# Block size of the per-level squares matmuls in the bidirectional HGRN2 scan

A Trainium2 kernel in Tile, reviewed for correctness before it was run.

## The reference

~~~python
import math
import jax
import jax.numpy as jnp
from jax import lax
import numpy as np
D_MODEL = 1024
BATCH = 1
SEQ = 1024
DEPTH = 1
MIX_WIDTH = D_MODEL
PLE_DIM = 256
DA_WIDTH = MIX_WIDTH // 2
DA_HEADS = 4
DA_V_DIM = DA_WIDTH // DA_HEADS
DA_HEAD_DIM = DA_V_DIM // 2
ROT_DIM = DA_HEAD_DIM // 4
ROPE_THETA = 500000.0
Q_BLOCK = 128
HG_WIDTH = MIX_WIDTH - DA_WIDTH
HG_HEADS = 4
HG_KEY_DIM = HG_WIDTH // HG_HEADS
HG_VAL_DIM = HG_WIDTH // HG_HEADS
CHUNK = 64
D_FF = 2816
CONV_WIDTH = 3
EPS = 1e-6
IN_SPLIT_SIZES = (
    DA_HEADS * 2 * DA_HEAD_DIM,
    DA_HEADS * 2 * DA_HEAD_DIM,
    DA_HEADS * DA_V_DIM,
    HG_HEADS * HG_KEY_DIM,
    HG_HEADS * HG_KEY_DIM,
    HG_HEADS * HG_KEY_DIM,
    HG_HEADS * HG_VAL_DIM,
    HG_HEADS * HG_VAL_DIM,
)
IN_COLS = sum(IN_SPLIT_SIZES)
IN_SPLIT_POINTS = tuple(int(c) for c in np.cumsum(IN_SPLIT_SIZES)[:-1])
kernel_name = "hybrid_diffattn_hgrn2_convglu_encoder"
def rmsnorm(x, g, eps=EPS):
    xf = x.astype(jnp.float32)
    y = xf * lax.rsqrt(jnp.mean(xf * xf, axis=-1, keepdims=True) + eps)
    return (y * g.astype(jnp.float32)).astype(x.dtype)
def partial_rotary(t, positions):
    half = ROT_DIM // 2
    inv_freq = ROPE_THETA ** (-jnp.arange(half, dtype=jnp.float32) / half)
    ang = positions.astype(jnp.float32)[..., None] * inv_freq
    cos = jnp.cos(ang)[:, :, None, None, :]
    sin = jnp.sin(ang)[:, :, None, None, :]
    tr = t[..., :ROT_DIM].astype(jnp.float32)
    x1, x2 = tr[..., :half], tr[..., half:]
    rot = jnp.concatenate([x1 * cos - x2 * sin, x2 * cos + x1 * sin], axis=-1)
    return jnp.concatenate([rot.astype(t.dtype), t[..., ROT_DIM:]], axis=-1)
def diff_attention(q, k, v, lam_q1, lam_k1, lam_q2, lam_k2, subln_g, lambda_init):
    B, S = q.shape[0], q.shape[1]
    f32 = jnp.float32
    lam = (jnp.exp(jnp.sum(lam_q1.astype(f32) * lam_k1.astype(f32)))
           - jnp.exp(jnp.sum(lam_q2.astype(f32) * lam_k2.astype(f32))) + lambda_init)
    scale = DA_HEAD_DIM ** -0.5
    qb = (q * scale).reshape(B, S // Q_BLOCK, Q_BLOCK, DA_HEADS, 2, DA_HEAD_DIM)
    qb = qb.transpose(1, 0, 2, 3, 4, 5)
    def block(qblk):
        s = jnp.einsum('bqhmd,bkhmd->bhmqk', qblk, k, preferred_element_type=f32)
        a = jax.nn.softmax(s, axis=-1)
        w = a[:, :, 0] - lam * a[:, :, 1]
        return jnp.einsum('bhqk,bkhe->bqhe', w.astype(v.dtype), v)
    o = lax.map(block, qb)
    o = o.transpose(1, 0, 2, 3, 4).reshape(B, S, DA_HEADS, DA_V_DIM)
    o = rmsnorm(o, subln_g) * (1.0 - lambda_init)
    return o.reshape(B, S, DA_HEADS * DA_V_DIM)
def _to_chunks(t):
    z, b, s, h, e = t.shape
    return t.reshape(z, b, s // CHUNK, CHUNK, h, e).transpose(2, 0, 1, 4, 3, 5)
def hgrn2_bidirectional(q, zf, zb, v, g, lb_gamma, norm_g, layer):
    B, S = q.shape[0], q.shape[1]
    f32 = jnp.float32
    H, dk, dv = HG_HEADS, HG_KEY_DIM, HG_VAL_DIM
    lb_all = jnp.cumsum(jax.nn.softmax(lb_gamma.astype(f32), axis=1), axis=1)
    lb = lb_all[:, layer].reshape(2, 1, 1, H, dk)
    q4 = q.reshape(B, S, H, dk).astype(f32)
    v4 = v.reshape(B, S, H, dv).astype(f32)
    z = jnp.stack([zf.reshape(B, S, H, dk), zb.reshape(B, S, H, dk)[:, ::-1]], 0).astype(f32)
    log_f = jnp.log(lb + (1.0 - lb) * jax.nn.sigmoid(z))
    k_in = (1.0 - lb) * jax.nn.sigmoid(-z)
    qd = jnp.stack([q4, q4[:, ::-1]], 0)
    vd = jnp.stack([v4, v4[:, ::-1]], 0)
    xs = (_to_chunks(qd), _to_chunks(k_in), _to_chunks(vd), _to_chunks(log_f))
    tri = jnp.tril(jnp.ones((CHUNK, CHUNK), dtype=bool))[:, :, None]
    def step(state, inp):
        qc, kc, vc, gc = inp
        bcum = jnp.cumsum(gc, axis=-2)
        b_last = bcum[..., -1:, :]
        o_inter = jnp.einsum('zbhtk,zbhkv->zbhtv', qc * jnp.exp(bcum), state)
        diff = bcum[..., :, None, :] - bcum[..., None, :, :]
        decay = jnp.exp(jnp.where(tri, diff, -jnp.inf))
        attn = jnp.einsum('zbhtk,zbhtsk->zbhts', qc, decay * kc[..., None, :, :])
        o_intra = jnp.einsum('zbhts,zbhsv->zbhtv', attn, vc)
        k_dec = kc * jnp.exp(b_last - bcum)
        new_state = (jnp.exp(b_last[..., 0, :])[..., None] * state
                     + jnp.einsum('zbhsk,zbhsv->zbhkv', k_dec, vc))
        return new_state, o_inter + o_intra
    state0 = jnp.zeros((2, B, H, dk, dv), f32)
    _, ys = lax.scan(step, state0, xs)
    ys = ys.transpose(1, 2, 0, 4, 3, 5).reshape(2, B, S, H, dv)
    o = ys[0] + ys[1][:, ::-1]
    o = rmsnorm(o, norm_g) * jax.nn.silu(g.reshape(B, S, H, dv).astype(f32))
    return o.reshape(B, S, H * dv).astype(q.dtype)
def conv_glu(h, w_gate, w_up, conv_w, conv_b, w_down):
    S = h.shape[1]
    a = h @ w_gate
    u = h @ w_up
    pad = CONV_WIDTH // 2
    ap = jnp.pad(a, ((0, 0), (pad, pad), (0, 0)))
    c = conv_b
    for j in range(CONV_WIDTH):
        c = c + ap[:, j:j + S] * conv_w[j]
    return (jax.nn.gelu(c, approximate=False) * u) @ w_down
def setup_inputs(seed: int = 0) -> dict:
    key = jax.random.key(seed)
    ks = jax.random.split(key, 24)
    f32 = jnp.float32
    def nrm(k, shape, scale):
        return jax.random.normal(k, shape, f32) * scale
    def gain(k, shape):
        return 1.0 + 0.05 * jax.random.normal(k, shape, f32)
    x = nrm(ks[0], (BATCH, SEQ, D_MODEL), 1.0)
    p = nrm(ks[1], (DEPTH, BATCH, SEQ, PLE_DIM), 1.0)
    offsets = jax.random.randint(ks[2], (BATCH, 1), 0, 1024, dtype=jnp.int32)
    positions = offsets + jnp.arange(SEQ, dtype=jnp.int32)[None, :]
    return {
        "x": x,
        "p": p,
        "positions": positions,
        "norm_mix_g": gain(ks[3], (DEPTH, D_MODEL)),
        "w_in": nrm(ks[4], (DEPTH, D_MODEL, IN_COLS), D_MODEL ** -0.5),
        "lam_q1": nrm(ks[5], (DEPTH, DA_HEAD_DIM), 0.1),
        "lam_k1": nrm(ks[6], (DEPTH, DA_HEAD_DIM), 0.1),
        "lam_q2": nrm(ks[7], (DEPTH, DA_HEAD_DIM), 0.1),
        "lam_k2": nrm(ks[8], (DEPTH, DA_HEAD_DIM), 0.1),
        "da_subln_g": gain(ks[9], (DEPTH, DA_V_DIM)),
        "hg_lb_gamma": gain(ks[10], (2, DEPTH + 1, HG_HEADS * HG_KEY_DIM)),
        "hg_norm_g": gain(ks[11], (DEPTH, HG_VAL_DIM)),
        "w_out": nrm(ks[12], (DEPTH, MIX_WIDTH, D_MODEL), MIX_WIDTH ** -0.5),
        "norm_ffn_g": gain(ks[13], (DEPTH, D_MODEL)),
        "w_ffn_gate": nrm(ks[14], (DEPTH, D_MODEL, D_FF), D_MODEL ** -0.5),
        "w_ffn_up": nrm(ks[15], (DEPTH, D_MODEL, D_FF), D_MODEL ** -0.5),
        "ffn_conv_w": nrm(ks[16], (DEPTH, CONV_WIDTH, D_FF), CONV_WIDTH ** -0.5),
        "ffn_conv_b": nrm(ks[17], (DEPTH, D_FF), 0.02),
        "w_ffn_down": nrm(ks[18], (DEPTH, D_FF, D_MODEL), D_FF ** -0.5),
        "norm_ple_g": gain(ks[19], (DEPTH, D_MODEL)),
        "w_ple": nrm(ks[20], (DEPTH, PLE_DIM, D_MODEL), PLE_DIM ** -0.5),
        "w_ple_gate": nrm(ks[21], (DEPTH, D_MODEL, D_MODEL), D_MODEL ** -0.5),
        "final_norm_g": gain(ks[22], (D_MODEL,)),
    }
def reference(x, p, positions, norm_mix_g, w_in, lam_q1, lam_k1, lam_q2, lam_k2,
              da_subln_g, hg_lb_gamma, hg_norm_g, w_out, norm_ffn_g, w_ffn_gate,
              w_ffn_up, ffn_conv_w, ffn_conv_b, w_ffn_down, norm_ple_g, w_ple,
              w_ple_gate, final_norm_g):
    B, S = x.shape[0], x.shape[1]
    for i in range(DEPTH):
        h = rmsnorm(x, norm_mix_g[i])
        proj = h @ w_in[i]
        da_q, da_k, da_v, hg_q, hg_zf, hg_zb, hg_v, hg_g = jnp.split(proj, IN_SPLIT_POINTS, axis=-1)
        da_q = partial_rotary(da_q.reshape(B, S, DA_HEADS, 2, DA_HEAD_DIM), positions)
        da_k = partial_rotary(da_k.reshape(B, S, DA_HEADS, 2, DA_HEAD_DIM), positions)
        da_v = da_v.reshape(B, S, DA_HEADS, DA_V_DIM)
        lambda_init = 0.8 - 0.6 * math.exp(-0.3 * i)
        o_da = diff_attention(da_q, da_k, da_v, lam_q1[i], lam_k1[i], lam_q2[i], lam_k2[i],
                              da_subln_g[i], lambda_init)
        o_hg = hgrn2_bidirectional(hg_q, hg_zf, hg_zb, hg_v, hg_g, hg_lb_gamma, hg_norm_g[i], i)
        x = x + jnp.concatenate([o_da, o_hg], axis=-1) @ w_out[i]
        x = x + conv_glu(rmsnorm(x, norm_ffn_g[i]), w_ffn_gate[i], w_ffn_up[i],
                         ffn_conv_w[i], ffn_conv_b[i], w_ffn_down[i])
        gate = jax.nn.sigmoid(rmsnorm(x, norm_ple_g[i]) @ w_ple_gate[i])
        x = x + (p[i] @ w_ple[i]) * gate
    return rmsnorm(x, final_norm_g)
_drawn_inputs = setup_inputs
def setup_inputs(seed=0):
    import zlib
    import numpy as np
    out = dict(_drawn_inputs(seed))
    spreads = {}
    factors = {'lam_q1': 64.0,
     'lam_k2': 3.056,
     'hg_lb_gamma': 3.796,
     'hg_norm_g': 2.912,
     'ffn_conv_b': 6.298,
     'norm_ple_g': 24.345,
     'da_subln_g': 2.764}
    for name, (base, spread) in spreads.items():
        noise = np.random.default_rng([zlib.crc32(name.encode()), seed]).standard_normal(out[name].shape)
        drawn = base * np.exp(spread * noise) if base else spread * noise
        out[name] = jnp.asarray(drawn.astype(out[name].dtype))
    for name, factor in factors.items():
        out[name] = (out[name] * factor).astype(out[name].dtype)
    return out
~~~

## The kernel before

This version passed the check below.

Parts that the change does not touch are left out, as marked.

~~~python
from contextlib import ExitStack, nullcontext
import numpy as np
import concourse.bass as bass
from concourse import mybir
F32 = mybir.dt.float32
F32R = mybir.dt.float32r
I32 = mybir.dt.int32
U8 = mybir.dt.uint8
AF = mybir.ActivationFunctionType
ALU = mybir.AluOpType
AX = mybir.AxisListType
PSUM = bass.MemoryType.PSUM
P = 128
S = 1024
D = 1024
NS = S // P
EPS = 1e-6
LAMBDA_INIT = 0.2
TAIL = "tail"
BLOCKS = ("a11", "a12", "a22", "s3", "s1", "s4", "s2", "a21")
SYNC = mybir.DependencyInfo(mybir.DependencyClass.Sync, mybir.DependencyReason.DATA)
D_FF = 2816
NF = D_FF // P
MAGIC = 12582912.0
SPILLED = (0, 1, 2, 4, 5, 6)
_PI_DIGITS = "3.14159265358979323846264338327950288419716939937510582097494459230781640628620899"
# ... lines 27 to 36 left out
def _constants():
# ... lines 38 to 48 left out
    return cst, msk
def vw(ap, dims, off=0):
    return bass.AP(ap.tensor, ap.offset + off, [list(ap.ap[0])] + [list(d) for d in dims])
def f32(ap):
    return ap.bitcast(F32)
class Net:
    def __init__(self, ctx, tc, t):
# ... lines 56 to 59 left out
        g = self.g = ctx.enter_context(tc.tile_pool(name="g", bufs=1))
        self.psD = ctx.enter_context(tc.tile_pool(name="psD", bufs=2, space=PSUM))
        self.psB = ctx.enter_context(tc.tile_pool(name="psB", bufs=2, space=PSUM))
        self.psE = ctx.enter_context(tc.tile_pool(name="psE", bufs=4, space=PSUM))
        self.psS = ctx.enter_context(tc.tile_pool(name="psS", bufs=2, space=PSUM))
        self.pool_d = ctx.enter_context(tc.tile_pool(name="d", bufs=9))
        self.pool_w = ctx.enter_context(tc.tile_pool(name="w", bufs=6))
        self.pool_raw = ctx.enter_context(tc.tile_pool(name="raw", bufs=3))
        self.pool_c = ctx.enter_context(tc.tile_pool(name="c", bufs=15))
        self.pool_s = ctx.enter_context(tc.tile_pool(name="s", bufs=4))
        pool_dram = ctx.enter_context(tc.tile_pool(name="dram", bufs=1, space=bass.MemoryType.DRAM))
        self.xd = [pool_dram.tile([P, D], F32, name=f"xd{i}") for i in range(NS)]
        self.od = [pool_dram.tile([P, S], F32, name=f"od{i}") for i in range(8)]
        self.ed = [pool_dram.tile([P, D], F32, name=f"ed{i}") for i in range(NS)]
        self.md = [pool_dram.tile([P, 8, 512], F32, name=f"md{i}") for i in range(NF // 2)]
# ... lines 75 to 77 left out
    def d(self, shape, dt=F32, name="d"):
        return self.pool_d.tile([P] + shape, dt, tag="d", name=self.n(name))
    def w(self, shape, name="w"):
        return self.pool_w.tile([P] + shape, F32R, tag="w", name=self.n(name))
    def raw(self, shape):
        return self.pool_raw.tile([P] + shape, F32, tag="raw", name=self.n("raw"))
    def full(self, pool, tag, shape, dt, name, **kw):
        t = pool.tile([P, 1024], dt, tag=tag, name=self.n(name), **kw)
# ... lines 86 to 96 left out
    def small(self, k, tag="sm", dt=F32, bufs=4):
        return self.pool_s.tile([P, k], dt, tag=f"{tag}{k}", name=self.n(tag), bufs=bufs)
    def D(self):
        return self.psD.tile([P, 512], F32, tag="D", name=self.n("D"))
    def B(self):
        return self.psB.tile([P, 1024], F32, tag="B", name=self.n("B"))
    def Sm(self):
        return self.psS.tile([P, 512], F32, tag="S", name=self.n("S"))
# ... lines 105 to 178 left out
    def setup(self):
        nc, t, g = self.nc, self.t, self.g
        cst = g.tile([P, 136], F32, name="cst")
# ... lines 182 to 190 left out
    def setup2(self):
        nc, t, g = self.nc, self.t, self.g
        self.msk = g.tile([P, 8, P], U8, name="msk")
# ... lines 194 to 206 left out
        cols = self.cols = g.tile([P, P], F32, name="cols")
        nc.vector.tensor_copy(cols, ps[:, 0:128])
        self.cw = lambda j, f: cols[:, j * 22 + f: j * 22 + f + 1]
        self.cb = lambda f: cols[:, 66 + f: 67 + f]
        self.norm_g = cols[:, 105:106]
        self.ple_g = lambda k: cols[:, 106 + k:107 + k]
        self.subln = g.tile([P, 1], F32, name="subln")
        nc.vector.tensor_scalar(self.subln, cols[:, 104:105], 1.0 - LAMBDA_INIT, None, ALU.mult)
# ... lines 215 to 220 left out
        nc.vector.tensor_tensor(out=e1, in0=gam[:, :, 1, :], in1=mx, op=ALU.subtract)
        nc.scalar.activation(e0, e0, AF.Exp)
        nc.scalar.activation(e1, e1, AF.Exp)
        nc.vector.tensor_tensor(out=e1, in0=e0, in1=e1, op=ALU.add)
        nc.vector.reciprocal(e1, e1)
        self.lb = g.tile([P, 2, 4], F32, name="lb")
        self.lb1 = g.tile([P, 2, 4], F32, name="lb1")
        nc.vector.tensor_tensor(out=self.lb, in0=e0, in1=e1, op=ALU.mult)
        nc.vector.tensor_scalar(self.lb1, self.lb, -1.0, 1.0, ALU.mult, ALU.add)
        lam = self.c([4, 64])
        for i, nm in enumerate(("lam_q1", "lam_k1", "lam_q2", "lam_k2")):
            nc.sync.dma_start(out=lam[:, i, :], in_=t[nm].to_broadcast([P, 64]))
        nc.vector.tensor_tensor(out=lam[:, 0, :], in0=lam[:, 0, :], in1=lam[:, 1, :], op=ALU.mult)
        nc.vector.tensor_tensor(out=lam[:, 2, :], in0=lam[:, 2, :], in1=lam[:, 3, :], op=ALU.mult)
        ls = self.small(2, "lam")
        nc.vector.tensor_reduce(ls, vw(lam, [[128, 2], [1, 64]]), AX.X, ALU.add)
        nc.scalar.activation(ls, ls, AF.Exp)
        self.nlam = g.tile([P, 1], F32, name="nlam")
        nc.vector.tensor_tensor(out=self.nlam, in0=ls[:, 1:2], in1=ls[:, 0:1], op=ALU.subtract)
        nc.vector.tensor_scalar(self.nlam, self.nlam, -LAMBDA_INIT, None, ALU.add)
    def setup_rotary(self):
        nc, t, g = self.nc, self.t, self.g
        v = nc.vector
        wk = self.c([1024])
        pi = self.c([P], I32)
        pf = wk[:, 512:640]
        nc.gpsimd.memset(pf, 0.0)
        nc.sync.dma_start(out=pi[0:8, :], in_=t["positions"].rearrange("o (t p) -> (o t) p", p=P))
        v.tensor_copy(pf[0:8, :], pi[0:8, :])
        ps = self.Sm()
        nc.tensor.transpose(ps[:, 0:128], pf, self.ident)
        pos = wk[:, 640:648]
        v.tensor_copy(pos, ps[:, 0:8])
        cnt = [0]
        def T():
            cnt[0] += 64
            return wk[:, cnt[0] - 64:cnt[0]]
        def rnd(dst, src):
            v.tensor_scalar(dst, src, MAGIC, MAGIC, ALU.add, ALU.subtract)
        ang, a, r, acc, sml, q = T(), T(), T(), T(), T(), T()
        v.tensor_tensor(out=ang.rearrange("p (t f) -> p t f", t=8), in0=vw(pos, [[1, 8], [0, 8]]),
                        in1=vw(self.invf, [[0, 8], [1, 8]]), op=ALU.mult)
        inv2pi = float(np.float32(0.15915494309189535))
        first = True
        for e in (22, 11, 0):
            c1, c2, c3 = _turn_parts(2 ** e)
            v.tensor_scalar(a, ang, 2.0 ** -e, MAGIC, ALU.mult, ALU.add)
            v.tensor_scalar(a, a, MAGIC, None, ALU.subtract)
            v.scalar_tensor_tensor(ang, a, -(2.0 ** e), ang, ALU.mult, ALU.add)
            v.tensor_scalar(r, a, c1, None, ALU.mult)
            rnd(q, r)
            v.tensor_tensor(out=r, in0=r, in1=q, op=ALU.subtract)
            if first:
                v.tensor_copy(acc, r)
                v.tensor_scalar(sml, a, c3, None, ALU.mult)
            else:
                v.tensor_tensor(out=acc, in0=acc, in1=r, op=ALU.add)
                v.scalar_tensor_tensor(sml, a, c3, sml, ALU.mult, ALU.add)
            v.scalar_tensor_tensor(sml, a, c2, sml, ALU.mult, ALU.add)
            first = False
        v.scalar_tensor_tensor(sml, ang, inv2pi, sml, ALU.mult, ALU.add)
        rnd(q, acc)
        v.tensor_tensor(out=acc, in0=acc, in1=q, op=ALU.subtract)
        v.tensor_tensor(out=acc, in0=acc, in1=sml, op=ALU.add)
        self.rot = []
        for shift, nm in ((0.25, "cos16"), (0.0, "sin16")):
            v.tensor_scalar(r, acc, shift, None, ALU.add)
            rnd(q, r)
            v.tensor_tensor(out=r, in0=r, in1=q, op=ALU.subtract)
            v.tensor_scalar(r, r, 6.283185307179586, 3.1415925, ALU.mult, ALU.min)
            v.tensor_scalar(r, r, -3.1415925, None, ALU.max)
            tab = g.tile([P, 8, 2, 8], F32, name=nm)
            rv = r.rearrange("p (t f) -> p t f", t=8)
            for j in range(2):
                nc.scalar.activation(tab[:, :, j, :], rv, AF.Sin)
            self.rot.append(tab)
    def first_norm(self):
        nc = self.nc
        self.hT = self.new_hT()
        x = self.t["x"]
        xts = []
        def load(n):
            for s in range(len(xts), min(n, NS)):
                xts.append(self.c2([1024], name="x"))
                self.load(out=xts[s], in_=x[0, s * P:(s + 1) * P, :])
        for n in (1, 2, 4):
            load(n)
            yield 0.0
        for s in range(NS):
            with self.tc.high_priority(offset=200):
                self.norm_tile(xts[s], self.gb, "n1", xts[s], self.B())
                self.put_hT(self.hT, xts[s], s)
            if s % 2:
                load(s + 7)
            yield 1.0
    def wcols(self, w, c0, n=128):
        hi, lo = self.w([8, n]), self.w([8, n])
        raw = self.raw([8, n])
        self.load(out=raw, in_=w[:, c0:c0 + n].rearrange("(k p) c -> p k c", p=P), free=True)
        self.split_into(hi, lo, raw, self.nc.gpsimd)
        return hi, lo
    def wpair(self, w, ca, cb, mk=None, first_eng=None):
        out = []
        for kg in range(2):
            mk = mk or (lambda: self.w([4, 256]))
            hi, lo = mk(), mk()
            raw = self.raw([4, 256])
            for j, c0 in enumerate((ca, cb)):
                self.load(out=raw[:, :, j * 128:(j + 1) * 128],
                                       in_=w[kg * 512:(kg + 1) * 512, c0:c0 + 128].rearrange("(k p) c -> p k c", p=P), free=True)
            self.split_into(hi, lo, raw, self.nc.gpsimd if kg or first_eng is None else first_eng)
            out += [(hi[:, k, :], lo[:, k, :]) for k in range(4)]
        return out
    def wrows(self, w, r0, c0, nk, mk=None, lo_eng=None):
        out = []
        for kp in range(0, nk, 2):
            mk = mk or (lambda: self.w([2, 512]))
            hi, lo = mk(), mk()
            raw = self.raw([2, 512])
            self.load(out=raw, in_=w[r0 + kp * P:r0 + (kp + 2) * P, c0:c0 + 512].rearrange("(k p) c -> p k c", p=P))
            self.split_into(hi, lo, raw, lo_eng or self.nc.gpsimd)
            out += [(hi[:, k, :], lo[:, k, :]) for k in range(2)]
        return out
    def hg_in(self, h, st):
        t = {}
        def cols(i, name):
            hi, lo = self.wcols(self.t["w_in"][0], 1536 + 512 * i + h * 128)
            yield
            dst = t[i] = self.c([1024], name=name)
            for half in range(2):
                ps = self.D()
                self.mm3(ps, [((hi[:, k, :], lo[:, k, :]), self.hT_r(self.hT, k, half)) for k in range(8)])
                self.nc.vector.tensor_copy(dst[:, half * 512:half * 512 + 512], ps)
                yield 5.2
            if i == 2:
                self.hg_gates(h, t, st)
        return [cols(0, "q"), cols(1, "F"), cols(2, "F")]
    def hg_gates(self, h, t, st):
        nc = self.nc
        q, F = t[0], [t[1], t[2]]
        K = [self.c([1024], name="K") for _ in range(2)]
        for z in range(2):
            nc.scalar.activation(K[z], F[z], AF.Sigmoid, scale=-1.0)
            nc.scalar.activation(F[z], F[z], AF.Sigmoid)
        for z in range(2):
            nc.vector.tensor_scalar(K[z], K[z], self.lb1[:, z, h:h + 1], None, ALU.mult)
            nc.vector.tensor_scalar(F[z], F[z], self.lb1[:, z, h:h + 1], self.lb[:, z, h:h + 1], ALU.mult, ALU.add)
        st.extend([K, F, q])
    def hg_in_v(self, h, st):
        nc, w, hT = self.nc, self.t["w_in"][0], self.hT
        wp = self.wpair(w, 3072 + h * 128, 3584 + h * 128)
        yield
        v, gs = self.c([8, 128], name="v"), self.c([8, 128], name="gs")
        for s2 in range(4):
            ps = self.D()
            for j in range(2):
                s = s2 * 2 + j
                self.mm3(ps[:, j * 256:(j + 1) * 256], [(self.hT_l(hT, k, s), wp[k]) for k in range(8)])
            pv = ps.rearrange("p (j z c) -> p j z c", j=2, z=2)
            o2 = slice(2 * s2, 2 * s2 + 2)
            nc.scalar.activation(v[:, o2, :], pv[:, :, 0, :], AF.Copy)
            nc.scalar.activation(gs[:, o2, :], pv[:, :, 1, :], AF.Copy)
            yield 5.2
        sg = self.c([8, 128], name="sg")
        nc.scalar.activation(sg, gs, AF.Sigmoid)
        nc.gpsimd.tensor_tensor(out=gs, in0=gs, in1=sg, op=ALU.mult)
        st.extend([v, gs])
    def squares(self, ps, x, y, n, off=False):
        for c in range(8):
            for b in range(128 // n):
                o = c * 128 + b * n
                t = o + (n if b == 0 else -n) if off else o
                self.nc.tensor.matmul(ps[b * n:(b + 1) * n, t:t + n], x[:, o:o + n], y(t, n), start=True, stop=True)
    def hgrn(self, h, st):
        nc = self.nc
        K, F, q = st[:3]
        kd = self.c2([1024], name="kd")
        nc.gpsimd.tensor_tensor(out=kd, in0=K[0], in1=K[1], op=ALU.add)
        Y = self.pool_d.tile([P, 2, 1024], F32, tag="Y", name=self.n("Y"), bufs=1)
        for z in range(2):
            nc.vector.tensor_tensor(out=Y[:, 1 - z, :], in0=F[z], in1=q, op=ALU.mult)
        A = self.c2([8, 128], name="A")
        ps = self.B()
        self.squares(ps, kd, lambda o, n: q[:, o:o + n], 64)
        pc = ps.rearrange("p (c t) -> p c t", c=8)
        for b in range(128 // 64):
            pb = slice(b * 64, b * 64 + 64)
            nc.vector.tensor_tensor(out=A[pb, :, pb], in0=pc[pb, :, pb],
                                    in1=vw(self.ident, [[0, 8], [1, 64]], b * 64)[pb], op=ALU.mult)
        yield 3.0
        for l in range(7):
            hh = 1 << l
            n = 1024 // hh
            nb = 512 // hh
            ps = self.B()
            X = self.c2([1024], name="X")
            for z in range(2):
                nc.scalar.activation(vw(X, [[2 * hh, nb], [1, hh]], z * hh), vw(K[z], [[2 * hh, nb], [1, hh]], z * hh),
                                     AF.Copy)
            if l < 6:
                self.squares(ps, X, lambda o, n: vw(Y, [[2 * hh, n // (2 * hh)], [1024 + hh, 2], [1, hh]], o), 64)
            else:
                self.squares(ps, X, lambda o, n: Y[:, o // 64 % 2, o:o + n], 64, True)
            kf = vw(K[0], [[2 * hh, nb], [1, hh]])
            nc.vector.tensor_tensor(out=kf, in0=kf, in1=vw(F[0], [[2, nb], [0, hh]], 1), op=ALU.mult)
            kb = vw(K[1], [[2 * hh, nb], [1, hh]], hh)
            nc.gpsimd.tensor_tensor(out=kb, in0=kb, in1=vw(F[1], [[2, nb], [0, hh]]), op=ALU.mult)
            yf = vw(Y, [[2 * hh, nb], [1, hh]], 1024 + hh)
            nc.vector.tensor_tensor(out=yf, in0=yf, in1=vw(F[0], [[2, nb], [0, hh]]), op=ALU.mult)
            yb = vw(Y, [[2 * hh, nb], [1, hh]])
            nc.vector.tensor_tensor(out=yb, in0=yb, in1=vw(F[1], [[2, nb], [0, hh]], 1), op=ALU.mult)
            for z in range(2):
                nc.gpsimd.tensor_tensor(out=F[z][:, 0:n // 2], in0=vw(F[z], [[2, n // 2]]),
                                        in1=vw(F[z], [[2, n // 2]], 1), op=ALU.mult)
            for b in range(2):
                pb, o = slice(b * 64, b * 64 + 64), (b if l < 6 else 1 - b) * 64
                to, frm = A[pb, :, o:o + 64], ps.rearrange("p (c t) -> p c t", c=8)[pb, :, o:o + 64]
                if l < 6:
                    nc.vector.copy_predicated(to, vw(self.msk, [[0, 8], [1, 64]], l * 128 + o)[pb], frm)
                else:
                    nc.vector.tensor_copy(to, frm)
            yield 4.0
        dec = self.small(16, "dec")
        for z in range(2):
            nc.vector.tensor_copy(dec[:, z * 8:z * 8 + 8], F[z][:, 0:8])
        yield "v"
        v, gs = st[3:]
        St, kvs = [self.c2([8, 128], name="St") for _ in range(2)], []
        for z in range(2):
            ps = self.B()
            KT = self.c2([8, 128], name="KT")
            for c in range(z, z + 7):
                nc.tensor.transpose(ps[:, c * 128:(c + 1) * 128], K[z][:, c * 128:(c + 1) * 128], self.ident)
            nc.scalar.activation(KT[:, z:z + 7, :],
                                 ps[:, z * 128:(z + 7) * 128].rearrange("p (c t) -> p c t", c=7), AF.Copy)
            kvs.append(self.B())
            for c in range(z, z + 7):
                nc.tensor.matmul(kvs[z][:, c * 128:(c + 1) * 128], KT[:, c, :], v[:, c, :], start=True, stop=True)
            yield 3.5
        for i in range(7):
            for z in range(2):
                c, to = (i, i + 1) if z == 0 else (7 - i, 6 - i)
                kvc = kvs[z][:, c * 128:(c + 1) * 128]
                if i == 0:
                    nc.vector.tensor_copy(St[z][:, to, :], kvc)
                else:
                    nc.vector.scalar_tensor_tensor(St[z][:, to, :], St[z][:, c, :], dec[:, z * 8 + c:z * 8 + c + 1],
                                                   kvc, ALU.mult, ALU.add)
        yield 4.0
        po = self.B()
        for c in range(8):
            sl = slice(c * 128, c * 128 + 128)
            nc.tensor.matmul(po[:, sl], A[:, c, :], v[:, c, :], start=True, stop=False)
            if c > 0:
                nc.tensor.matmul(po[:, sl], Y[:, 1, sl], St[0][:, c, :], start=False, stop=(c == 7))
            if c < 7:
                nc.tensor.matmul(po[:, sl], Y[:, 0, sl], St[1][:, c, :], start=False, stop=True)
        yield 5.0
        o = self.c2([8, 128], name="o")
        sq = self.c2([8, 128], name="sq")
        oT = self.oT[4 + h] = (self.c2 if 4 + h in SPILLED else self.c)([1024], name="oT")
        pov = po.rearrange("p (c t) -> p c t", c=8)
        halves = [slice(0, 4), slice(4, 8)]
        rs = []
        for hs in halves:
            nc.scalar.activation(sq[:, hs, :], pov[:, hs, :], AF.Square)
            nc.vector.tensor_tensor(out=o[:, hs, :], in0=pov[:, hs, :], in1=gs[:, hs, :], op=ALU.mult)
            ssq = self.small(4, "hgq")
            nc.vector.tensor_reduce(ssq, sq[:, hs, :], AX.X, ALU.add)
            nc.vector.tensor_scalar(ssq, ssq, -0.5 / 128, -0.5 * EPS, ALU.mult, ALU.add)
            rs.append(self.rsq(ssq, 4, "hg"))
        for i, hs in enumerate(halves):
            nc.vector.tensor_tensor(out=o[:, hs, :], in0=o[:, hs, :], in1=vw(rs[i], [[1, 4], [0, 128]]), op=ALU.mult)
        yield 8.0
        yield TAIL
        for half in range(2):
            ps = self.Sm()
            for j in range(4):
                nc.tensor.transpose(ps[:, j * 128:(j + 1) * 128], o[:, half * 4 + j, :], self.ident)
            nc.scalar.activation(oT[:, half * 512:half * 512 + 512], ps, AF.Copy, scale=self.norm_g)
        yield 0.9
        self.spill(4 + h)
    def da_v(self, hp, out):
        nc, w = self.nc, self.t["w_in"][0]
        wp = self.wpair(w, 1024 + hp * 256, 1024 + hp * 256 + 128)
        yield
        v = [self.c([8, 128], name="v") for _ in range(2)]
        for s2 in range(4):
            ps = self.D()
            for j in range(2):
                s = s2 * 2 + j
                self.mm3(ps[:, j * 256:(j + 1) * 256], [(self.hT_l(self.hT, k, s), wp[k]) for k in range(8)])
            pv = ps.rearrange("p (j z c) -> p j z c", j=2, z=2)
            for z in range(2):
                nc.scalar.activation(v[z][:, 2 * s2:2 * s2 + 2, :], pv[:, :, z, :], AF.Copy)
            yield 5.2
        out[2 * hp:2 * hp + 2] = v
    def da_qk(self, h, out, mk=None):
        nc, w = self.nc, self.t["w_in"][0]
        wp = self.wpair(w, h * 128, 512 + h * 128, mk, self.nc.gpsimd if mk is None else self.nc.vector)
        yield
        qk = [self.c([4, 2, 128], name="qk") for _ in range(2)]
        for s2 in range(4):
            ps = self.D()
            for j in range(2):
                s = s2 * 2 + j
                self.mm3(ps[:, j * 256:(j + 1) * 256], [(self.hT_l(self.hT, k, s), wp[k]) for k in range(8)])
            pv = ps.rearrange("p (s z c) -> p s z c", s=2, z=2)
            o = slice(2 * (s2 % 2), 2 * (s2 % 2) + 2)
            nc.scalar.activation(qk[s2 // 2][:, o, 0, :], pv[:, :, 0, :], AF.Copy, scale=0.125)
            nc.scalar.activation(qk[s2 // 2][:, o, 1, :], pv[:, :, 1, :], AF.Copy)
            yield 5.2
        tmp = self.c([2, 2, 4, 4, 16])
        for half in range(2):
            t = qk[half]
            X = vw(t, [[256, 4], [64, 4], [1, 16]])
            tm = tmp[:, half]
            for i in range(2):
                nc.gpsimd.tensor_tensor(out=tm[:, i], in0=X, in1=vw(self.rot[i], [[16, 4], [0, 4], [1, 16]], half * 64),
                                        op=ALU.mult)
            nc.vector.tensor_tensor(out=vw(t, [[256, 4], [64, 4], [1, 8]]), in0=tm[:, 0, :, :, 0:8],
                                    in1=tm[:, 1, :, :, 8:16], op=ALU.subtract)
            nc.vector.tensor_tensor(out=vw(t, [[256, 4], [64, 4], [1, 8]], 8), in0=tm[:, 0, :, :, 8:16],
                                    in1=tm[:, 1, :, :, 0:8], op=ALU.add)
        yield "late"
        for z in range(2):
            hi, lo = self.c([1024], F32R, "qkT"), self.c([1024], F32R, "qkT")
            for half in range(2):
                ps = self.D() if mk is None else self.Sm()
                for j in range(4):
                    nc.tensor.transpose(ps[:, j * 128:(j + 1) * 128], qk[half][:, j, z, :], self.ident)
                sl = slice(half * 512, half * 512 + 512)
                self.split_into(hi[:, sl], lo[:, sl], ps)
            out.append((hi, lo))
        yield 1.8
    def attn(self, h, qkT, v):
        nc = self.nc
        qs, ks = qkT
        oT = self.oT[h] = (self.c2 if h in SPILLED else self.c)([1024], name="oT")
        ws, halves = {}, {}
        def score(qt):
            half, j = qt // 4, qt % 4
            if j == 0:
                halves[half] = (self.c2([4, 128], name="o"), self.small(4, "atq"), self.small(4, "ats"))
            s0 = halves[half][2][:, j:j + 1]
            s1 = self.small(1, "at1")
            nm = self.small(2, "atm")
            e = []
            scs = [self.B() for _ in range(2)]
            qq = slice(qt * 128, qt * 128 + 128)
            mm = None
            for n in range(2):
                kk = slice(n * 512, n * 512 + 512)
                for j, (a, b) in enumerate(((0, 0), (0, 1), (1, 0))):
                    for m in (1, 0):
                        pr = slice(m * 64, m * 64 + 64)
                        with self.after(mm), self.tc.high_priority(offset=200):
                            first = mm is None
                            mm = nc.tensor.matmul(scs[m][:, kk], qs[a][pr, qq], ks[b][pr, kk], start=j == 0, stop=j == 2).ins
                        if first and self.last_exp is not None:
                            self.tc.add_manual_dep(mm, self.last_exp.name, SYNC, reason="both maps at once")
            for m in range(2):
                sc = scs[m]
                nc.vector.tensor_reduce(nm[:, m:m + 1], sc, AX.X, ALU.max, negate=True)
                em = self.c2([1024], name="e")
                self.last_exp = nc.scalar.activation(em, sc, AF.Exp, bias=nm[:, m:m + 1],
                                                     accum_out=(s0 if m == 0 else s1)).ins
                e.append(em)
            cf = self.small(1, "atc")
            nc.vector.reciprocal(cf, s1)
            nc.vector.tensor_scalar(cf, cf, s0, self.nlam, ALU.mult, ALU.mult)
            nc.vector.scalar_tensor_tensor(e[0], e[1], cf, e[0], ALU.mult, ALU.add)
            ws[qt] = e[0]
        def av(qt):
            half, j = qt // 4, qt % 4
            o, ssq, _ = halves[half]
            e = ws.pop(qt)
            wT = self.c2([8, 128], name="wT")
            for kk in range(2):
                ps = self.Sm()
                for i in range(4):
                    k = kk * 4 + i
                    nc.tensor.transpose(ps[:, i * 128:(i + 1) * 128], e[:, k * 128:(k + 1) * 128], self.ident)
                nc.scalar.activation(wT[:, kk * 4:kk * 4 + 4, :].rearrange("p k q -> p (k q)"), ps, AF.Copy)
            po = self.Sm()
            for k in range(8):
                nc.tensor.matmul(po[:, 0:128], wT[:, k, :], v[:, k, :], start=(k == 0), stop=(k == 7))
            nc.scalar.activation(o[:, j, :], po[:, 0:128], AF.Square, accum_out=ssq[:, j:j + 1])
            nc.scalar.activation(o[:, j, :], po[:, 0:128], AF.Copy)
        def fin_norm(half):
            o, ssq, s0 = halves[half]
            v4 = self.small(4, "atv")
            nc.vector.scalar_tensor_tensor(v4, s0, -0.5 * EPS, s0, ALU.mult, ALU.mult)
            nc.vector.scalar_tensor_tensor(v4, ssq, -0.5 / 128, v4, ALU.mult, ALU.add)
            r = self.rsq(v4, 4, "at")
            nc.gpsimd.tensor_tensor(out=o, in0=o, in1=vw(r, [[1, 4], [0, 128]]), op=ALU.mult)
        def fin_tr(half):
            o = halves[half][0]
            ps = self.Sm()
            for j in range(4):
                nc.tensor.transpose(ps[:, j * 128:(j + 1) * 128], o[:, j, :], self.ident)
# ... lines 622 to 681 left out
    def w2(self, shape, dt=F32R):
        return self.pool_w2.tile([P] + shape, dt, tag="w2", name=self.n("w2"))
    def ct(self, shape, dt=F32, name="ct"):
        return self.pool_ct.tile([P] + shape, dt, tag="ct", name=self.n(name))
    def wf(self, shape):
        return self.pool_w.tile([P] + shape, F32, tag="w", name=self.n("wf"))
    def out_b(self):
        nc = self.nc
        gb = self.gb_load("norm_ffn_g", self.wf([1024]))
        wps = [self.wout(512, 0, lo_eng=nc.vector),
               self.wout(512, 1, lambda: self.w2([2, 512]))]
        sp = None
        self.T = {}
        wg, wu = self.t["w_ffn_gate"][0], self.t["w_ffn_up"][0]
        mkr = lambda: self.raw([4, 256])
        self.ahead = []
        self.pin = None
        for s in range(NS):
# ... lines 700 to 714 left out
            if s == 7:
                raws = self.s_raw(wu, 0, lambda: self.c([4, 256]))
            if s:
                self.put_T(self.xr[s - 1], s - 1)
# ... lines 719 to 727 left out
        u = self.unit(wg, 1, self.banks_ds, None, self.gate_done(1), True,
                      self.s_raw(wg, 256, lambda: self.w2([4, 256], F32)))
        next(u)
        next(u)
# ... lines 732 to 886 left out
    def banks_b(self):
        return [self.psE.tile([P, 512], F32, tag="E", name=self.n("E")) for _ in range(4)]
# ... lines 889 to 905 left out
    def up_done(self, j, early=False):
        nc, v = self.nc, self.nc.vector
        def f(what, out, bank):
# ... lines 909 to 918 left out
            a11, a21 = out[0][:, 0:512], out[0][:, 512:1024]
            md = lambda nm, n=1: self.md[j][:, BLOCKS.index(nm):BLOCKS.index(nm) + n, :]
            if not k:
                self.store(out=md("a11"), in_=a11)
# ... lines 923 to 935 left out
    def up(self):
        wg, wu = self.t["w_ffn_gate"][0], self.t["w_ffn_up"][0]
        mkr, mkw = lambda: self.raw([4, 256]), lambda: self.w2([4, 256], F32)
        for j in range(NF // 2):
            if j:
# ... lines 941 to 1031 left out
    def down_chunk(self, blocks, kinds, acc, rest=None, last=None):
        v = self.nc.vector
        X, Y = kinds
# ... lines 1035 to 1083 left out
    def down(self):
        nc = self.nc
        a = [self.ct([2, 512], name="acc") for _ in range(2)]
        acc = lambda i: a[i // 2][:, i % 2, :]
        self.xr = [None] * 8
        for n, i in enumerate((4, 5, 6, 7, 0, 1, 2, 3)):
# ... lines 1090 to 1143 left out
    def ple(self):
        nc, t, v = self.nc, self.t, self.nc.vector
        self.prev = self.loaded
        def gate(s, hl, r, mid=None):
# ... lines 1148 to 1166 left out
            for i, (c0, c1) in enumerate(((0, 512), (512, 768), (768, 1024))):
                ns, half, o = slice(c0, c1), c0 // 512, slice(c0 % 512, c0 % 512 + c1 - c0)
                ps = self.psE.tile([P, 512], F32, tag="E", name=self.n("E"))
# ... lines 1170 to 1185 left out
        def turned():
            return self.psE.tile([P, 512], F32, tag="E", name=self.n("E")) if early[0] else self.Sm()
# ... lines 1188 to 1209 left out
        for s in range(NS):
            gate(s, hls[s], rms(s), lambda: hls.append(turn(s + 1)))
    def run(self, g):
        for _ in g:
            pass
    def build(self):
# ... lines 1216 to 1219 left out
        with tc.tile_pool(name="xa", bufs=8) as px:
# ... lines 1221 to 1267 left out
            def first():
                a = self.da_v(0, v)
                b = self.da_qk(0, qk[0], lambda: self.c([4, 256], F32R, "w"))
                next(a)
                yield 0.0
# ... lines 1273 to 1322 left out
        with tc.tile_pool(name="xb", bufs=4) as pw2, tc.tile_pool(name="xt", bufs=4) as pct:
# ... lines 1324 to 1331 left out
_INS = ["x", "p", "positions", "norm_mix_g", "w_in", "lam_q1", "lam_k1", "lam_q2", "lam_k2", "da_subln_g",
        "hg_lb_gamma", "hg_norm_g", "w_out", "norm_ffn_g", "w_ffn_gate", "w_ffn_up", "ffn_conv_w", "ffn_conv_b",
        "w_ffn_down", "norm_ple_g", "w_ple", "w_ple_gate", "final_norm_g"]
def kernel(**inputs):
# ... lines 1336 to 1342 left out
    for name, a in feed.items():
        arrays[f"in_{name}"] = a
        t[name] = nc.dram_tensor(f"in_{name}", a.shape, mybir.dt.from_np(a.dtype), kind="ExternalInput").ap()
    t["out"] = nc.dram_tensor("out_0", (1, S, D), F32, kind="ExternalOutput").ap()
# ... lines 1347 to 1352 left out
~~~

## The change

At levels 0 to 4 of the HGRN2 doubling scan, two positions interact only inside an aligned group of at most 32 positions. The change therefore computes those levels as 32×32 diagonal blocks instead of 64×64 ones. This uses narrower column tiles of the PE array and skips products that the level mask would discard. Level 5 keeps 64, and level 6 keeps its off-diagonal form.

~~~diff
--- before.py
+++ after.py
@@ -417,9 +417,10 @@
             for z in range(2):
                 nc.scalar.activation(vw(X, [[2 * hh, nb], [1, hh]], z * hh), vw(K[z], [[2 * hh, nb], [1, hh]], z * hh),
                                      AF.Copy)
             if l < 6:
-                self.squares(ps, X, lambda o, n: vw(Y, [[2 * hh, n // (2 * hh)], [1024 + hh, 2], [1, hh]], o), 64)
+                self.squares(ps, X, lambda o, n: vw(Y, [[2 * hh, n // (2 * hh)], [1024 + hh, 2], [1, hh]], o),
+                             32 if l < 5 else 64)
             else:
                 self.squares(ps, X, lambda o, n: Y[:, o // 64 % 2, o:o + n], 64, True)
             kf = vw(K[0], [[2 * hh, nb], [1, hh]])
             nc.vector.tensor_tensor(out=kf, in0=kf, in1=vw(F[0], [[2, nb], [0, hh]], 1), op=ALU.mult)
~~~

## The check

The check is the build for the chip, then a run in the instruction-level simulator with its race detector on. The run must end, and the outputs must be finite and agree with the reference within bounds. The ways it can end:

A. it passes
B. a data race: two accesses to the same memory (SBUF, PSUM or DRAM) that nothing orders, a PSUM bank conflict among them
C. a semaphore race: a wait that different increments can meet, or an increment or clear that is not ordered with a wait and can change what the wait sees
D. deadlock or hang: instructions wait on each other for ever, whether the build finds the cycle, the simulator stops, or the run times out
E. NaN or inf turns up in an output or on the way
F. wrong values: finite, but they differ from the reference by more than the check allows
G. a read of memory that was never written or still holds another tile's data, or an access out of bounds
H. the build refuses the kernel: no space, an operand or instruction that the hardware rules do not allow, or a check of the builder such as low-precision accumulation
I. the chip stops the program with an error

## The review, before the run

**What the matmuls write.** `squares` loops `for b in range(128 // n)` and writes `ps[b * n:(b + 1) * n, t:t + n]` with `t = o = c*128 + b*n`. With n = 64, each chunk c gets two full 64×64 diagonal blocks. With n = 32 it gets four 32×32 diagonal blocks:
- partitions 0–31 at columns 0–31
- partitions 32–63 at columns 32–63
- partitions 64–95 at columns 64–95
- partitions 96–127 at columns 96–127

**What the reader takes.** This is the least trusted place. The consumer is unchanged. For b in 0, 1 it forms `pb, o = slice(b * 64, b * 64 + 64), (b if l < 6 else 1 - b) * 64`, so `frm` is `[pb, :, o:o + 64]`. It then runs `copy_predicated(to, vw(self.msk, ...)[pb], frm)`.

For b = 0, partitions 0–31 are read at columns 0–63 of each chunk, and only columns 0–31 were written. Partitions 32–63 are read at columns 0–63, and only 32–63 were written. The same holds for b = 1. Half of the data operand, 256 of 512 fp32 words per partition, was not written by anything in this `ps` tile.

**What those words hold.** `ps = self.B()` is a fresh tile at every level, from a pool with `bufs=2`. Its slots have already carried `norm_tile`'s tiles, the `kd` squares and the previous levels. `start=True` clears written bits, not data, and no memset covers the tile. At l = 0 the off-diagonal quarters are therefore still an earlier tile's bytes, or NaN if never touched.

**Does the mask save it?** Numerically, yes. At level l the valid pairs lie within 2·hh ≤ 32 for l ≤ 4, so the mask should be zero on the unwritten quarters and nothing stale would reach `A`. However, the predicate gates the write to `to`. The instruction's input access pattern still streams all 64 columns, and a simulator that checks reads against the owning tile sees the whole operand.

The old code reads exactly what it writes:
- The 64-blocks are copied by two half-partition instructions rather than one 128-wide masked copy.
- Level 6 reads at `1 - b`, where `off` put the data.
- KT copies only the seven transposed chunks.

The change breaks that pairing for l = 0..4.

**Other checks.**
- Moving operand: `vw(Y, [[2 * hh, n // (2 * hh)], [1024 + hh, 2], [1, hh]], o)` has n elements. At l = 4 it is 1 × 2 × 16 = 32, and at l = 0 it is 16 × 2 × 1 = 32. At l = 5 n stays 64, because 32 // 64 would be 0. The offset o is a multiple of 2·hh. Safe.
- Stationary operand: `x[:, o:o+32]`, with K = 128 and M = 32. Safe.
- Output start partitions are 0, 32, 64 and 96. The Trainium skill's TensorE page allows column tiles at all four. Partition 96 is new here, so a small builder risk remains.
- PSUM bits: every matmul is `start=True, stop=True` with no accumulation, so clearing a bank × quadrant loses no sum. Each 32-column output stays inside one bank.
- Ordering: Tile derives the edges. The copy waits on the tile's matmuls, and the next use of the slot waits on the copy. The in-place updates of K and Y still follow the reads. No semaphore is hand-written in this part, and slot counts are unchanged, so there is no new race or deadlock.
- The first `self.squares(ps, kd, ..., 64)` is unchanged and matches its reader, which multiplies by `ident`.
- If the read were tolerated, the values would be the same as before.

**Conclusion.** The first `hgrn` call at l = 0 should be stopped at `copy_predicated` for reading PSUM words its tile never wrote. The main alternative is a simulator that ignores unselected elements, in which case the version passes.

A 12%, B 1%, C 0.5%, D 0.5%, E 3%, F 2%, G 76%, H 4.5%, I 0.5%.

Forecast: G.

## The result

The version read memory that it had not written, or went out of bounds.

~~~text
RuntimeError: Attempt to read data for psum tensor B240_1589 (id: 81) accessed memory that's potentially conflicting with
  - B235_1565 (line 102, 
~~~

## The repair

A later version passed the same check. Against the failing version:

~~~diff
--- before.py
+++ after.py
@@ -395,28 +395,28 @@
         nc = self.nc
         K, F, q = st[:3]
         kd = self.c2([1024], name="kd")
         nc.gpsimd.tensor_tensor(out=kd, in0=K[0], in1=K[1], op=ALU.add)
         Y = self.pool_d.tile([P, 2, 1024], F32, tag="Y", name=self.n("Y"), bufs=1)
         for z in range(2):
             nc.vector.tensor_tensor(out=Y[:, 1 - z, :], in0=F[z], in1=q, op=ALU.mult)
         A = self.c2([8, 128], name="A")
         ps = self.B()
-        self.squares(ps, kd, lambda o, n: q[:, o:o + n], 64)
+        self.squares(ps, kd, lambda o, n: q[:, o:o + n], 32)
         pc = ps.rearrange("p (c t) -> p c t", c=8)
-        for b in range(128 // 64):
-            pb = slice(b * 64, b * 64 + 64)
+        for b in range(128 // 32):
+            pb = slice(b * 32, b * 32 + 32)
             nc.vector.tensor_tensor(out=A[pb, :, pb], in0=pc[pb, :, pb],
-                                    in1=vw(self.ident, [[0, 8], [1, 64]], b * 64)[pb], op=ALU.mult)
+                                    in1=vw(self.ident, [[0, 8], [1, 32]], b * 32)[pb], op=ALU.mult)
         yield 3.0
         for l in range(7):
             hh = 1 << l
-            n = 1024 // hh
+            nf = 1024 // hh
             nb = 512 // hh
             ps = self.B()
             X = self.c2([1024], name="X")
             for z in range(2):
                 nc.scalar.activation(vw(X, [[2 * hh, nb], [1, hh]], z * hh), vw(K[z], [[2 * hh, nb], [1, hh]], z * hh),
                                      AF.Copy)
             if l < 6:
                 self.squares(ps, X, lambda o, n: vw(Y, [[2 * hh, n // (2 * hh)], [1024 + hh, 2], [1, hh]], o),
                              32 if l < 5 else 64)
@@ -425,25 +425,26 @@
             kf = vw(K[0], [[2 * hh, nb], [1, hh]])
             nc.vector.tensor_tensor(out=kf, in0=kf, in1=vw(F[0], [[2, nb], [0, hh]], 1), op=ALU.mult)
             kb = vw(K[1], [[2 * hh, nb], [1, hh]], hh)
             nc.gpsimd.tensor_tensor(out=kb, in0=kb, in1=vw(F[1], [[2, nb], [0, hh]]), op=ALU.mult)
             yf = vw(Y, [[2 * hh, nb], [1, hh]], 1024 + hh)
             nc.vector.tensor_tensor(out=yf, in0=yf, in1=vw(F[0], [[2, nb], [0, hh]]), op=ALU.mult)
             yb = vw(Y, [[2 * hh, nb], [1, hh]])
             nc.vector.tensor_tensor(out=yb, in0=yb, in1=vw(F[1], [[2, nb], [0, hh]], 1), op=ALU.mult)
             for z in range(2):
-                nc.gpsimd.tensor_tensor(out=F[z][:, 0:n // 2], in0=vw(F[z], [[2, n // 2]]),
-                                        in1=vw(F[z], [[2, n // 2]], 1), op=ALU.mult)
-            for b in range(2):
-                pb, o = slice(b * 64, b * 64 + 64), (b if l < 6 else 1 - b) * 64
-                to, frm = A[pb, :, o:o + 64], ps.rearrange("p (c t) -> p c t", c=8)[pb, :, o:o + 64]
+                nc.gpsimd.tensor_tensor(out=F[z][:, 0:nf // 2], in0=vw(F[z], [[2, nf // 2]]),
+                                        in1=vw(F[z], [[2, nf // 2]], 1), op=ALU.mult)
+            n = 32 if l < 5 else 64
+            for b in range(128 // n):
+                pb, o = slice(b * n, b * n + n), (b if l < 6 else 1 - b) * n
+                to, frm = A[pb, :, o:o + n], ps.rearrange("p (c t) -> p c t", c=8)[pb, :, o:o + n]
                 if l < 6:
-                    nc.vector.copy_predicated(to, vw(self.msk, [[0, 8], [1, 64]], l * 128 + o)[pb], frm)
+                    nc.vector.copy_predicated(to, vw(self.msk, [[0, 8], [1, n]], l * 128 + o)[pb], frm)
                 else:
                     nc.vector.tensor_copy(to, frm)
             yield 4.0
         dec = self.small(16, "dec")
         for z in range(2):
             nc.vector.tensor_copy(dec[:, z * 8:z * 8 + 8], F[z][:, 0:8])
         yield "v"
         v, gs = st[3:]
         St, kvs = [self.c2([8, 128], name="St") for _ in range(2)], []
~~~

## Which parts matter

Each of these was run through the same check:

- only the part of the repair at lines 404 to 409 (from `self.squares(ps, kd, lambda o, n: q[:, o:o + n], 64)`) of the failing version: read memory that it had not written, or went out of bounds, as before
- the repair without its part at lines 404 to 409 (from `self.squares(ps, kd, lambda o, n: q[:, o:o + n], 64)`) of the failing version: passed the check

## Why

**The fault.** The change makes the PE write less of a PSUM tile than the Vector engine later reads from it. The writer is now `32 if l < 5 else 64` in the call to `squares`. The reader was left at 64: `pb, o = slice(b * 64, b * 64 + 64), (b if l < 6 else 1 - b) * 64`, with `frm` taking `[pb, :, o:o + 64]`.

**The arithmetic.** `squares` writes `ps[b * n:(b + 1) * n, t:t + n]` with `t = c * 128 + b * n` when `off` is false. With n = 32, each chunk of 128 columns gets four blocks: partitions 0–31 at columns 0–31, 32–63 at 32–63, 64–95 at 64–95, and 96–127 at 96–127.

The first copy, b = 0, reads partitions 0–63 at columns 0–63 of every chunk. On partitions 0–31, columns 32–63 were never written in this tile. On partitions 32–63, columns 0–31 were never written. Over eight chunks, that leaves 256 of the 512 words read per partition unwritten. The copy for b = 1 has the same gap.

**How the message arises.** `ps = self.B()` is a new tile on PSUM bytes that earlier tiles have used. Bytes that the new tile does not write still belong to the tile that held them earlier. The tool names a read for `B240_1589` that meets bytes of `B235_1565`. Its line 102 is the `tile` call inside `B()`. The mask operand of `copy_predicated` does not help: it chooses what is stored in `to`, while all of `frm` counts as read.

**The repair.** The curing lines are in the level loop: `n = 32 if l < 5 else 64`, `for b in range(128 // n)`, the slices of width `n`, and the mask view `[[0, 8], [1, n]]`. Each copy now reads exactly one block row that `squares` wrote. The mask offset `l * 128 + o` follows `o`, so every position still copied meets the same mask element as before. This is a cure, since the unwritten words are no longer read.

The runs of parts agree. The repair without lines 404 to 409 passes. Lines 404 to 409 alone fail as before, because the loop's copies are still 64 wide. Those lines narrow the `kd` product and its reader together, and that pair already matched at 64. Renaming `n` to `nf` cures nothing: `F` is updated before `n` is set to 32, and the lambda has its own `n`.

**Values.** The full repair writes the off-diagonal quarters of each 64-block of `A` only at level 5, and the `po` matmuls then read all of `A[:, c, :]`. Because that version passes, level 5 must supply those quarters. Anything stale left there at levels 0 to 4 would therefore have been overwritten.

**Not settled.** The message is cut off and names no instruction. The contents of `msk` are left out.

## On a chip

Probably no harm on a chip. The Trainium skill's PSUM page says that unwritten bytes keep their old data and stay readable by VectorE, so the copy would read stale words without an error. By the argument under Values, which rests on the passing repair, the mask drops those words or level 5 overwrites them before `A` is used. No chip run is shown.

## The review in hindsight

The review was right, and its deciding step was to set the writer's new blocks against the unchanged reader: "Half of the data operand, 256 of 512 fp32 words per partition, was not written by anything in this `ps` tile." It then kept two questions apart: whether the mask protects the values, and whether the checker counts the whole operand as read. Its answer to the second was "The instruction's input access pattern still streams all 64 columns", and the refused read bears that out.

One of its statements is not settled by the evidence. It gave the mask as zero on the unwritten quarters, from the level structure alone. The lines that build `msk` are left out, so this was an inference, and the review did word it as "should be".

The builder risk it kept open for output partition 96 is closed by the passing repair, which still writes there.

## What to carry to other kernels

When a producer's block size changes, list the rectangles it now writes, partitions by columns, and compare them with every rectangle its consumers read. A predicate or mask on a copy limits what is stored, not what is read, so its data operand must be written in full. In a pool whose slots rotate, the words a tile skips can still belong to an earlier tile, and the simulator then refuses a copy's read of them even where the values would not matter.
